# A block with convolution, pooling, gated branches and an MLP

A Trainium2 kernel in Tile, and a series of changes to it. Each change is traced through the code, then its result is given.

The kernel handles 2048 tokens in two blocks of 1024. Large products run as "octets", seven products over four weight quarters, each made of TensorE matmuls on F32R high and low parts that accumulate in "mm" PSUM tiles. The SP queue loads weights through "wr" tiles, ScalarE and VectorE split them and evacuate the sums, and intermediates such as `vd`, `ud` and `mxd` pass through DRAM tiles. Generators held in `Lane` objects trace convolution, pooling and statistics a few steps at a time whenever a unit calls `bg`. Tile orders every tile access by its data dependences, while `ordered` and `behind` add NoSync edges that keep the main line in sequence and hold background work behind it.

## The inputs

The reference program's inputs, by name, type and shape:

~~~text
x: float32 [1, 2048, 1024]
norm_mix_pre: float32 [1, 1024]
w_in: float32 [1, 1024, 3584]
pool_w: float32 [1, 4, 128, 128]
pool_scale: float32 [1, 512]
w_pool_out: float32 [1, 512, 1024]
conv_w: float32 [1, 31, 512]
conv_b: float32 [1, 512]
conv_ln_g: float32 [1, 512]
conv_ln_b: float32 [1, 512]
w_conv_out: float32 [1, 512, 1024]
w_o: float32 [1, 1024, 1024]
norm_mix_post: float32 [1, 1024]
norm_mlp_pre: float32 [1, 1024]
w_up: float32 [1, 1024, 4096]
w_down: float32 [1, 4096, 1024]
norm_mlp_post: float32 [1, 1024]
~~~

## The kernel

This version passes the check below. Parts that the changes do not touch are left out, as marked.

~~~python
from contextlib import ExitStack, contextmanager, nullcontext
import concourse.bass as bass
import concourse.tile as tile
from concourse import mybir
from concourse._compat import with_exitstack
from concourse.masks import make_identity
F32 = mybir.dt.float32
F32R = mybir.dt.float32r
I32 = mybir.dt.int32
AF = mybir.ActivationFunctionType
ALU = mybir.AluOpType
NOSYNC = mybir.DependencyInfo(mybir.DependencyClass.NoSync, mybir.DependencyReason.SCHED_ONLY)
P = 128
D = 1024
SEQ = 2048
T = 512
TB = 1024
NB = SEQ // TB
DC = D // P
CPS = DC // 2
CW = 512
CC = CW // P
TAPS = 31
DFF = 4096
SLABS = DFF // D
WINDOWS = (2, 4, 8, 16)
HALO = 16
EPS = 1e-6
AHEAD = 260
URGENT = 1500
SQ = 2.0**-24
MAGIC = float(0x5F3759DF)
C_PRE = 0
C_PSC = 8
C_CB = 12
C_LG = 16
C_LB = 20
C_POST = 24
C_MPRE = 32
C_MPOST = 40
C_CNT = 48
C_CW = C_CNT + 4 * HALO
NCONST = C_CW + CC * TAPS
GLU, POOL, GA, GB = (((4, 2), (5, 3)), ((0, 1),), ((6, 8), (7, 9)), ((10, 12), (11, 13)))
IN_OCTS = GLU + POOL + GA + GB
START = ((0, 1), (0, 2), (1, 2), (1, 1), (0, 5), (0, 6), (0, 3), (0, 7))
START += ((1, 6), (0, 4), (1, 5), (1, 7), (1, 3), (1, 4))
ORDER = (1, 2, 6, 5, 7, 3, 4)
IDLE = (7, 5)
def f32(ap):
    return ap.bitcast(F32)
@with_exitstack
def block_kernel(
    ctx: ExitStack,
    tc: tile.TileContext,
    xt: bass.AP,
    w_in: bass.AP,
    w_pool: bass.AP,
    w_po: bass.AP,
    w_co: bass.AP,
    w_o: bass.AP,
# ... lines 62 to 65 left out
):
    nc = tc.nc
    def pool(name, bufs, stack=ctx, **kw):
        return stack.enter_context(tc.tile_pool(name=name, bufs=bufs, **kw))
    PS = dict(space=bass.MemoryType.PSUM)
    p_const = pool("const", 1)
    p_dram = pool("dram", 1, space=bass.MemoryType.DRAM)
    p_sm = pool("psm", 2)
    p_wr = pool("pwr", 4)
    p_ws = pool("pws", 2)
    p_wh = pool("pwh", 3)
    p_wl = pool("pwl", 3)
# ... lines 78 to 83 left out
    def mk(pl, tag, dt=F32, shape=(P, TB)):
        return pl.tile(list(shape), dt, tag=tag, name=nm(tag))
    def dram(tag, shape=(P, TB), dt=F32):
        return p_dram.tile(list(shape), dt, tag=nm(tag), name=nm(tag))
    def two(ap):
        return ap.rearrange("p (c t) -> p c t", c=2)
    def per_token(ap):
        return ap.unsqueeze(1).to_broadcast([P, 2, T])
    def add(o, a, b):
        return nc.vector.tensor_tensor(o, a, b, op=ALU.add)
    def sub(o, a, b):
        return nc.vector.tensor_tensor(o, a, b, op=ALU.subtract)
    def mul(o, a, b):
        return nc.vector.tensor_tensor(o, a, b, op=ALU.mult)
    def load(o, src):
        return nc.sync.dma_start(o, src)
    def aside(o, src):
        return nc.gpsimd.dma_start(o, src)
    def store(o, src):
        return nc.scalar.dma_start(o, src)
# ... lines 104 to 107 left out
    def ordered(i):
        to = marks.get(mybir.EngineType.PE)
        if to is not None:
            tc.add_manual_dep(i.ins, to.name, NOSYNC, reason="main line")
        return i
    class InOrder:
# ... lines 114 to 116 left out
        def skip(self):
            self.at = len(nc.cur_bb.bb.instructions)
        def __call__(self):
            for i in nc.cur_bb.bb.instructions[self.at :]:
                if i.engine in self.engines:
                    if i.engine in self.last:
                        tc.add_manual_dep(i, self.last[i.engine].name, NOSYNC, reason="in order")
# ... lines 124 to 126 left out
    def behind():
        traced = nc.cur_bb.bb.instructions
        last, at = traced[-1], dict(marks)
        yield
        start = next(k for k in reversed(range(len(traced))) if traced[k] is last) + 1
        for i in traced[start:]:
            to = at.get(i.engine, at.get(mybir.EngineType.PE))
            if to is not None:
                tc.add_manual_dep(i, to.name, NOSYNC, reason="background")
    cst = p_const.tile([P, NCONST], F32, tag="cst", name="cst")
    ident = p_const.tile([P, P], F32R, tag="ident", name="ident")
    ones = p_const.tile([P, P], F32R, tag="ones", name="ones")
    nc.gpsimd.memset(f32(ones), 1.0)
    inv_d = p_const.tile([P, 1], F32, tag="invd", name="inv_d")
    nc.gpsimd.memset(inv_d, 1.0 / D)
    inv_c = p_const.tile([P, 1], F32, tag="invc", name="inv_c")
    nc.gpsimd.memset(inv_c, 1.0 / CW)
    vd = [dram("vd", (P, TAPS - 1 + SEQ)) for _ in range(CC)]
    ud = [dram("ud", (P, HALO + SEQ)) for _ in range(CC)]
    def clear_halos():
        zero = mk(p_ws, "ws")[:, : TAPS - 1]
        nc.gpsimd.memset(zero, 0.0)
        for c in range(CC):
            aside(vd[c][:, : TAPS - 1], zero)
            aside(ud[c][:, :HALO], zero[:, :HALO])
# ... lines 152 to 159 left out
    fd, lod = {}, {}
    def col(i):
        return cst[:, i : i + 1]
    def split(src, pl, tag):
        hi = mk(pl, tag, F32R)
        lo = mk(pl, tag, F32R)
        nc.scalar.copy(hi, src)
        sub(lo, src, f32(hi))
        return hi, lo
    def split_w(src, n=TB, low=None, home=None):
        hi = mk(*(home or (p_wh, "wh")), F32R)
        lo = mk(*(home or (p_wl, "wl")), F32R)
        nc.scalar.copy(hi[:, :n], src[:, :n])
        if low is None:
            sub(lo[:, :n], src[:, :n], f32(hi[:, :n]))
        else:
            load(f32(lo), low)
        return hi, lo
    ahead = [AHEAD]
    def load_w(src, key):
        with tc.high_priority(offset=ahead[0]):
            raw = mk(p_wr, "wr")
            load(raw, src)
            known = kept.get((key, "low"))
            w = split_w(raw) if known is None else None
            if key is None:
                return w
        if w is None:
            with tc.high_priority(offset=260):
                w = split_w(raw, low=known)
        if known is None:
            kept[key, "low"] = dram("kept")
            later.append((kept[key, "low"], f32(w[1])))
        return w
# ... lines 194 to 199 left out
    def passes(n):
        order = [(0, k, p) for k in range(n - 1) for p in (0, 1)]
        order += [(1, k, 0) for k in range(n - 1)]
        return order + [(0, n - 1, 0), (0, n - 1, 1), (1, n - 1, 0)]
    def matmuls(ps, w, at, rhs, start=True, stop=True, main=True):
        order = passes(len(rhs))
        for n, (wp, k, xp) in enumerate(order):
            i = nc.tensor.matmul(
                ps,
                w[wp][:, (at + k) * P : (at + k + 1) * P],
                rhs[k][xp],
                start=start and n == 0,
                stop=stop and n == len(order) - 1,
                skip_group_check=True,
            )
            if main and n == 0:
                ordered(i)
        return i
    def psum(lab):
        return ps_mm.tile([P, TB], F32, tag="mm", name=nm(lab))
    def cell_rhs(cells):
        return [
            tuple(part[:, c * T : (c + 1) * T] for part in cell) for cell in cells for c in (0, 1)
        ]
    def product(ps, w, cells, start=True, stop=True):
        rhs = cell_rhs(cells)
        i = [matmuls(half_of(ps, q), w, 4 * q, rhs, start, stop) for q in (0, 1)]
        mark(i[1])
# ... lines 228 to 235 left out
        def get(q):
            if q not in raw:
                raw[q] = mk(p_wr, "wr")
                load(raw[q], src[q])
            return raw[q]
# ... lines 241 to 286 left out
    def token_parts(ops, raw, pl, tag, tmp, order=(1, 2, 5, 6, 3, 7, 4)):
# ... lines 288 to 291 left out
        J = (0, 1)
        B = [(0, 0), (1, 0)], [(0, 1), (1, 1)], [(2, 0), (3, 0)], [(2, 1), (3, 1)]
# ... lines 294 to 327 left out
        def need(self, i):
            while len(self.ops.get(i, ())) < 2:
                next(self.gen)
            return self.ops[i]
    class Octet:
# ... lines 333 to 343 left out
        def prepare(self, i):
            self.w[i] = self.weight(i)
        def run(self, i, then, bg):
            w, cells = self.w.pop(i, None) or self.weight(i), self.parts.need(i)
            if then is not None:
                self.parts.need(then)
            acc = {1: "x", 2: "z", 6: "x", 5: "y", 7: "x", 3: "y", 4: "x"}[i]
            if i in (1, 2, 5):
                self.ps[acc] = psum(self.lab)
            ps = self.ps[acc]
            product(ps, w, cells, start=i in (1, 2, 5), stop=i in (2, 3, 4))
            flush()
            if i == 1:
                self.s1 = self.held(ps)
                if self.s2 is not None:
                    self.sink(0, 0, self.s2, self.s1)
            elif i == 2 and self.s1 is None:
                self.s2 = self.held(ps)
            elif i == 2:
                self.sink(0, 0, ps, self.s1)
            elif i == 6:
                self.s6 = self.held(ps)
            elif i == 5:
                self.s5 = self.held(ps)
            elif i == 7:
                self.sink(1, 1, ps, self.s5)
            elif i == 3:
                self.sink(0, 1, ps, self.s6)
            else:
                self.sink(1, 0, ps, None)
            bg()
    LOOK, NORM = (4, 4, 4, 2, 2, 2, 2, 2, 2), (0, 1)
    class Plain:
# ... lines 377 to 379 left out
        def get(self, q):
            self.raw[q] = mk(p_wr, "wr")
            load(self.raw[q], self.src[q])
# ... lines 383 to 385 left out
        def weight(self, m, t, k):
# ... lines 387 to 392 left out
            if not t:
                kept[self.key, (1, 2, "21", 4)[q], "low"] = o = dram("kept")
                aside(o, f32(w[1]))
            return w
        def prepare(self, *job):
            self.w[job] = self.weight(*job)
        def run(self, job, then, bg):
            m, t, k = job
            w = self.w.pop(job, None) or self.weight(*job)
            cells = self.parts.need(self.part(job))
            if then is not None:
                self.parts.need(then)
            if k == 0:
                self.ps = psum(self.lab)
            product(self.ps, w, cells, start=k == 0, stop=k == 1)
            flush()
            bg()
            if k and t:
                self.sink(m, t, self.ps, None)
            elif k:
                self.block[m] = tr()
                mark(nc.scalar.copy(self.block[m], self.ps))
        def norm(self, m):
            o = self.block[m]
            mul(two(o), two(o), per_token(r0[0]))
            self.sink(m, 0, o, None)
    def run_first(o, p, bg, dve):
        jobs = [(o, (m, 1, k)) for m in (0, 1) for k in (0, 1)]
        jobs += [(p, i) for i in (5, 6, 3, 7, 4)]
        for n, (u, i) in enumerate(jobs[:-1]):
            v, j = jobs[min(n + LOOK[n], len(jobs) - 1)]
            u.run(i, v.part(j) if v is o else j, bg)
            if n in NORM:
                dve.skip()
                o.norm(NORM.index(n))
                dve()
    def run_octets(octets, bg, left=None):
        jobs = [(octets[k], i) for k, i in START]
        jobs += [(o, i) for o in octets[2:] for i in ORDER]
        if left is not None:
            jobs.insert(1, (left, 4))
        for n, (o, i) in enumerate(jobs):
            o.run(i, jobs[min(n + (2 if n > 3 else 1), len(jobs) - 1)][1], bg)
            if (o, i) == (octets[1], 1):
                o.raw.clear()
    G = T // P
    def small(tag, n, dt=F32):
        return mk(p_sm, tag, dt, (P, 2 * G))[:, :n]
    def root_acc(st, ss, inv_n, at=0, start=None, stop=True):
        for g in range(G):
            nc.tensor.matmul(
                st[:, at + g : at + g + 1], ss[:, g * P : (g + 1) * P], inv_n,
                start=start is None or (start and g == 0), stop=stop, skip_group_check=True,
            )
    def root_psum():
        return mk(ps_rb, "rb", F32, (P, T))
    def idle(n, tile, to=None):
        for k in range(n):
            i = nc.tensor.matmul(
                tile.rearrange("p (g q) -> p g q", g=G),
                ones, ones.unsqueeze(1).to_broadcast([P, G, P]), start=True, stop=True,
            ).ins
            if to is not None and k == 0:
                tc.add_manual_dep(i, to.name, NOSYNC, reason="in order")
        return tile
    def root_pe(*ss, inv_n):
        st = root_psum()
        for t, s in enumerate(ss):
            root_acc(st, s, inv_n, t * G)
        return st[:, : len(ss) * G]
    def root_dve(st, q=None):
# ... lines 464 to 496 left out
        return y
    def root_short(a, scale):
        n = a.shape[1]
        def sm(tag, dt=F32):
# ... lines 501 to 534 left out
    def spread_whole(y):
# ... lines 536 to 541 left out
        return rb
    def spread_pe(dg, w=None, order=False):
        rb = mk(ps_rb, "rb", F32, (P, T))
        if isinstance(dg, tuple):
# ... lines 546 to 563 left out
    def spread_steps(y, tmp, lag, got):
        halves = range(y.shape[1] // G)
        dgs = [spread_dve(y[:, t * G : (t + 1) * G], tmp) for t in halves]
        yield lag
        for t in halves:
            got(t, spread_pe(dgs[t]))
# ... lines 570 to 573 left out
    class Squares:
        def __init__(self, tmp):
            self.tmp, self.ss = tmp, None
        def add(self, src, scale=1.0, own=False):
            sq = src if own else mk(*self.tmp)
            nc.scalar.activation(sq, src, AF.Square, scale=scale)
            if self.ss is None:
                self.ss = sq
            else:
                add(self.ss, self.ss, sq)
        def total(self):
            o = self.ss[:, :T]
            add(o, o, self.ss[:, T:])
            return o
# ... lines 588 to 596 left out
    BIG, TR = (p_big, "big"), (p_tr, "tr")
    W = HALO + TB
    def tr(dt=F32):
        return mk(*TR, dt)
    nc.scalar.activation(small("s1", G), f32(ones)[:, :G], AF.Sigmoid)
# ... lines 602 to 604 left out
    def window(n=TB):
        return mk(p_v, "v", F32, (P, n))
    ORDER_X = tuple((c, t) for t in (0, 1) for c in (0, 1, 2, 3))
# ... lines 608 to 613 left out
        def get(c, t):
            if (c, t) not in kept:
                kept[c, t] = make(c, t)
            return kept[c, t]
# ... lines 618 to 683 left out
    def in_stats(b):
        r = mk(p_ss, "r", F32, (P, W))[:, :TB]
        for t in (0, 1):
            sq = Squares(TR)
            for c in range(CPS):
                x = tr()
                load(x, xt[b, c, t])
                yield 1
                sq.add(x)
            yield 1
            ss = sq.total()
            yield 3
            def got(_, rb):
                nc.scalar.copy(r[:, t * T : (t + 1) * T], rb)
            yield from inv_rms_steps([ss], inv_d, TR, 4, got)
        r_in[b] = r
    def input_parts(b, ops):
        x = load_x(b, {})
        r = r_in[b]
        def make(c, t):
            gained(x[c, t], x[c, t], C_PRE, c)
            mul(two(x[c, t]), two(x[c, t]), per_token(r[:, t * T : (t + 1) * T]))
            return x[c, t]
        yield from token_parts(ops, lazily(make), *BIG, TR)
# ... lines 708 to 733 left out
    def pool_in(b, parts):
        def sink(m, t, ps, s):
            o = block_out(ps, s)
            if o is ps:
                o = tr()
                mark(nc.scalar.copy(o, ps))
            for i in (0, 1):
                at = HALO + b * TB + t * T
                load(ud[2 * m + i][:, at : at + T], o[:, i * T : (i + 1) * T])
        return [Octet(w_in, 2, b, parts, sink, "pool", "sums")]
    def gate(b, parts, at, to, lab, keep):
        def one(u):
            def sink(m, t, ps, s):
                g = block_out(ps, s)
                o = tr() if g is ps else g
                mark(nc.scalar.activation(o, g, AF.Sigmoid))
                store(to[b, u + 2 * m, t], o)
            return Octet(w_in, at + u, b, parts, sink, lab, keep)
        return [one(0), one(1)]
    sums, done = {}, set()
    def conv_steps(b, groups, ahead=True):
        def get(c):
            v = window(TAPS - 1 + TB)
            load(v, vd[c][:, b * TB : b * TB + TAPS - 1 + TB])
            return v
        v = None
        for c in groups:
            if v is None:
                v = get(c)
                yield 1
            nv = None
            acc = mk(p_y, "y")
            for k in range(TAPS):
                wk = col(C_CW + c * TAPS + k)
                if k == 0:
                    nc.vector.tensor_scalar(
                        acc, v[:, :TB], wk, col(C_CB + c), op0=ALU.mult, op1=ALU.add
                    )
                else:
                    nc.vector.scalar_tensor_tensor(
                        acc, v[:, k : k + TB], wk, acc, op0=ALU.mult, op1=ALU.add
                    )
                if ahead and k == 15 and c != groups[-1]:
                    nv = get(c + 1)
                yield
            v = nv
            if c == 0:
                sums[b] = mk(p_ss, "sm")
                nc.vector.tensor_copy(sums[b], acc)
            else:
                add(sums[b], sums[b], acc)
            load(yd[b, c, 0], acc)
            yield
    def norm_steps(b, lag):
# ... lines 788 to 805 left out
        for c in range(CC):
# ... lines 807 to 809 left out
            load(yd[b, c, 0], y[c])
            sq = ss if c == 0 else tr()
            nc.scalar.activation(sq, y[c], AF.Square)
            if c % 2:
# ... lines 814 to 817 left out
        r = mk(p_ss, "r", F32, (P, W))[:, :TB]
        halves = [ss[:, t * T : (t + 1) * T] for t in (0, 1)]
        def got(t, rb):
            nc.scalar.copy(r[:, t * T : (t + 1) * T], rb)
        yield from inv_rms_steps(halves, inv_c, TR, lag, got)
        prefetch(0)
        yield 1
        sg = {}
        for c in range(CC + 1):
            if c < CC:
                if c + 1 < CC:
                    prefetch(c + 1)
                mul(y[c], y[c], r)
                sg[c] = tr()
                nc.scalar.activation(
                    sg[c], y[c], AF.Sigmoid, scale=col(C_LG + c), bias=col(C_LB + c)
                )
                nc.scalar.activation(
                    y[c], y[c], AF.Identity, scale=col(C_LG + c), bias=col(C_LB + c)
                )
            if c:
                mul(y[c - 1], y[c - 1], sg[c - 1])
                load(zd[b, c - 1, 0], y[c - 1])
            yield 1
    pw = [p_pw.tile([P, CW], F32R, tag=f"pw{i}", name=f"pw{i}") for i in (0, 1)]
    def pool_weight():
        raw = mk(p_wr, "wr")[:, :CW]
        load(raw, w_pool)
        nc.scalar.copy(pw[0], raw)
        sub(pw[1], raw, f32(pw[0]))
    def pool_steps(b, alone):
        def get(g):
            s, u = window(W), tr()
            load(s, ud[g][:, b * TB : b * TB + W])
            load(u, ud[g][:, HALO + b * TB : HALO + b * TB + TB])
            return s, u
        s, u = get(0)
        yield 1
        for g in range(CC):
            w, m = WINDOWS[g], 1
            while m < w:
                lo = HALO - (w - 2 * m)
                s2 = window(W) if alone or m in (2, 8) else mk(p_ss, "r", F32, (P, W))
                add(s2[:, lo:], s[:, lo:], s[:, lo - m : W - m])
                s, m = s2, 2 * m
                yield
            if b == 0:
                mul(
                    s[:, HALO : HALO + w],
                    s[:, HALO : HALO + w],
                    cst[:, C_CNT + g * HALO : C_CNT + g * HALO + w],
                )
            nc.vector.scalar_tensor_tensor(
                u, s[:, HALO:], 1.0 / w, u, op0=ALU.mult, op1=ALU.subtract
            )
            if g + 1 == CC:
                done.add(("windows", b))
            yield 1
            hl = split(u, *TR)
            if g + 1 < CC:
                s, u = get(g + 1)
            yield 2
            ps = psum("mix")
            for t in (0, 1):
                h = slice(t * T, (t + 1) * T)
                matmuls(ps[:, h], pw, g, [tuple(p[:, h] for p in hl)], main=False)
            o = tr()
            nc.scalar.activation(o, ps, AF.Copy, scale=col(C_PSC + g))
            yield
            load(mxd[b, g, 0], o)
            yield
    def cell_of(d, homes):
        hi, lo = (mk(*home, F32R) for home in homes)
        load(f32(lo), d)
        return hi, lo
    def parted(hi, lo):
        nc.scalar.copy(hi, f32(lo))
        sub(lo, f32(lo), f32(hi))
        return hi, lo
    def fetch(d, b):
        with tc.high_priority(offset=60):
            cells = [cell_of(d[b, c, 0], (BIG, BIG)) for c in range(CC)]
            return [parted(*c) for c in cells]
    def fetch_spread(d, b):
        homes = [BIG] * CC + [(p_ws, "ws")] * 2 + [TR] * 2
        cells = [cell_of(d[b, c, 0], (homes[c], homes[CC + c])) for c in range(CC)]
        return [parted(*c) for c in cells]
    def half(cells, t):
        return [tuple(p[:, t * T : (t + 1) * T] for p in hl) for hl in cells]
    def ahead_by_one(keys, fetch_one, n=1):
        coming = []
        for i, k in enumerate(keys):
            while len(coming) <= n and i + len(coming) < len(keys):
                coming.append(fetch_one(keys[i + len(coming)]))
            yield k, coming.pop(0)
    def branch_a(b, mixed, bg):
        def gate_of(k):
            sg = tr()
            with tc.high_priority(offset=150) if b else nullcontext():
                load(sg, sad[(b, *k)])
            return sg
        keys = [(c, t) for c in range(CPS) for t in (0, 1)]
        for (c, t), sg in ahead_by_one(keys, gate_of, 2):
            if t == 0:
                w = load_w(w_po[c], ("po", c))
            ps = psum("A")
            for q in (0, 1):
                i = matmuls(ps[:, q * T : (q + 1) * T], w, CC * q, half(mixed, t))
            mark(i)
            flush()
            with tc.high_priority(offset=URGENT):
                mark(mul(sg, ps, sg))
            load(mad[b, c, t], sg)
            bg()
    def merge(b, bg, made=none):
        z = fetch(zd, b)
        merged = {}
        def gate_of(k):
            sg, ma = tr(), tr()
            with tc.high_priority(offset=100) if b else nullcontext():
                load(sg, sbd[(b, *k)])
                load(ma, mad[(b, *k)])
            return sg, ma
        keys = [(c, t) for c in range(CPS) for t in (0, 1)]
        for (c, t), (sg, ma) in ahead_by_one(keys, gate_of, 1 + b):
            if t == 0:
                w = load_w(w_co[c], ("co", c))
            ps = psum("B")
            for q in (0, 1):
                i = matmuls(ps[:, q * T : (q + 1) * T], w, CC * q, half(z, t))
            mark(i)
            flush()
# ... lines 950 to 954 left out
            else:
                add(sg, sg, ma)
                merged[c, t] = split(sg, *BIG)
            bg()
        return merged
    q2, floors = {}, {}
    def out_proj(b, merged, halves, bg, made, early=none):
# ... lines 962 to 970 left out
        for ts in halves:
            sq = {t: Squares(TR) for t in ts}
            for c in range(CPS):
                ws = [load_w(w_o[c % 2, 2 * (c // 2) + i], ("wo", c, i)) for i in (0, 1)]
                for t in ts:
                    ps = psum("wo")
                    for i in (0, 1):
                        for k in (0, 1):
                            i_mm = matmuls(
                                ps[:, i * T : (i + 1) * T], ws[k], 4 * i,
                                cell_rhs([merged[2 * k + j, t] for j in (0, 1)]),
                                start=k == 0, stop=k == 1,
# ... lines 983 to 987 left out
                    gained(o[c, t], ps, C_POST, c)
                    bg()
                    if (c, t) == (1, 1):
                        early()
                    if chain is not None:
                        with behind():
                            if next(chain, 0) == 0 and c >= 2:
                                made(raw, 2)
            for t in ts:
                for c in range(CPS):
                    x[c, t] = mk(*BIG)
                    aside(x[c, t], xt[b, c, t])
            def roots(ts=ts, sq=sq):
                def got(k, rb):
                    rbs[ts[k]] = rb
                with tc.high_priority(offset=URGENT):
                    ss = [sq[t].total() for t in ts]
                if ts == halves[-1]:
                    yield 1
                with tc.high_priority(offset=URGENT):
                    st = root_pe(*ss, inv_n=inv_d)
                    y = root_dve(st)
                    g = spread_steps(y, None, 1, got)
                    next(g)
                yield 1
                drain(g)
            chain = roots()
        return chain
    WO = tuple((o, i) for i in ((1, 2),) for o in (0, 1) for i in (1, 2))
    WO += tuple((o, i) for i in (6, 7, 4, 5, 3) for o in (0, 1))
    def merged_parts(ops, cells):
        raw = lambda c, t: cells[c, t]
        t1, t2 = {}, {}
        def minus(a, b, home=TR):
            o = mk(*home)
            sub(o, a, b)
            return o
        def part(i, j, x):
            ops.setdefault(i, []).append(split(x, *BIG))
        J = (0, 1)
        for j in J:
# ... lines 1029 to 1054 left out
        def get(q):
            t = mk(p_wr, "wr")
            load(t, src[q])
            return t
# ... lines 1059 to 1080 left out
    def out_proj_2(b, cells, made):
# ... lines 1082 to 1117 left out
        STEPS, MADE = {(1, 4): 1, (0, 5): 2}, ((0, 3), (1, 3))
# ... lines 1119 to 1151 left out
    def mlp_scale(b, buf):
# ... lines 1153 to 1169 left out
        if b:
            f = floors[b] = p_const.tile([P, G], F32, tag="floor", name="floor")
# ... lines 1172 to 1176 left out
        q = p_const.tile([P, 2 * G], F32, tag=f"q{b}", name=f"q{b}")
# ... lines 1178 to 1181 left out
    def mlp_up(b, parts):
        def one(u):
            f, other = {}, {}
            late = (b and u >= 2) or u >= 4
            def fetch_other():
                h = u - SLABS
                for k, at in (
# ... lines 1189 to 1193 left out
            def sink(m, t, ps, s):
# ... lines 1195 to 1201 left out
                def keep(i, cell, how=load):
                    fd[b, u, i] = dram("fd")
                    how(fd[b, u, i], cell)
                if (m, t) != (0, 1) or not late:
                    keep((m, t), o, store)
                if b and (m, t) == (0, 0):
                    for k, d in other.items():
                        if k == "T4":
                            sub(d, d, other["T2"])
                        else:
                            sub(d, o, d)
                        keep(k, d, aside)
                if len(f) == 3 and (1, 0) not in f:
                    d = tr()
                    sub(d, f[1, 1], f[0, 1])
                    keep("t3", d)
                    if late:
                        sub(f[0, 1], f[0, 1], f[0, 0])
                        keep("t1", f[0, 1])
                    if late:
                        e = f["e"] = tr()
                        add(e, d, f[0, 0])
                        keep("t2", e)
                if late and (m, t) == (1, 0):
                    h = tr()
                    sub(h, o, f["e"])
                    keep("t4", h)
            o = Octet(w_up, u, b, parts, sink, "up", "sums" if u < 2 else None)
            return then(fetch_other, o, 2 if u == 1 else 1) if b else o
        return [one(u) for u in range(2 * SLABS)]
    def chain_of(*gens):
        for g in gens:
            yield from g
    class Lane:
        def __init__(self, rate, *gens):
            self.rate, self.gens, self.credit, self.wait = rate, list(gens), 0, 0
        def __call__(self):
            if self.wait:
                self.wait -= 1
                return
            self.credit += self.rate
            while self.credit >= 1 and self.gens:
                self.credit -= 1
                n = next(self.gens[0], 0)
                if n == 0:
                    self.gens.pop(0)
                    self.credit += 1
                elif n:
                    self.wait, self.credit = n - 1, 0
        def empty(self):
            with behind():
                for g in self.gens:
                    drain(g)
            self.gens = []
    lanes = []
    def bg():
        with behind():
            for lane in lanes:
                lane()
    def drain(gen):
        for _ in gen:
            pass
    def empty():
        for lane in lanes:
            lane.empty()
        lanes.clear()
    def run(*octets, **left):
        run_octets([o for group in octets for o in group], bg, **left)
    ahead[0] = 45
# ... lines 1271 to 1277 left out
    def opening():
        act = InOrder(mybir.EngineType.Activation)
        idle(20, root_psum())
        with tc.high_priority(offset=URGENT):
            parts.step()
            o1.prepare(0, 0, 0)
            parts.need(("u", 0))
            parts.need(("u", 1))
            o1.prepare(0, 0, 1)
            n0.squares()
            o1.prepare(1, 0, 0)
            n1.squares()
        dve()
        o1.run((0, 0, 0), None, none)
        o1.run((0, 0, 1), None, none)
        with tc.high_priority(offset=URGENT):
            n0.sums()
            n0.root()
            o1.prepare(1, 0, 1)
            act()
            o2.prepare(1)
        dve()
        o1.run((1, 0, 0), None, none)
        with tc.high_priority(offset=URGENT):
            n0.spread()
            n1.sums()
            cells0(0, 0), cells0(1, 0)
            parts.need(1)
            n1.root()
        r0[0] = n0.r
        dve()
        o1.run((1, 0, 1), None, none)
        with tc.high_priority(offset=URGENT):
            cells0(2, 0), cells0(3, 0)
            parts.need(2)
            o2.prepare(2)
        dve()
        o2.run(1, None, none)
        with tc.high_priority(offset=URGENT):
            n1.spread()
            cells0(0, 1), cells0(1, 1)
            parts.need(8)
        dve()
        o2.run(2, None, none)
        dve.skip()
        with tc.high_priority(offset=URGENT):
            cells0(2, 1), cells0(3, 1)
            parts.need(3)
        dve()
    opening()
    with behind():
        clear_halos()
    tail = Lane(1.9, conv_steps(0, (0,)))
    stats = Lane(1, in_stats(1))
    def then(f, o, at=4):
        was = o.run
        def run(i, *a):
            was(i, *a)
            if i == at:
                f()
        o.run = run
        return o
    def after_glu():
        ahead[0] = AHEAD
        lanes.append(tail)
    def more():
        pool_weight()
        tail.gens.append(chain_of(pool_steps(0, True), conv_steps(0, (1, 2, 3), False)))
        tail.rate = 3
    pi = pool_in(0, parts)[0]
    run_first(o1, then(lambda: lanes.append(stats), then(after_glu, o2, 6)), bg, dve)
    run(
        [then(more, pi)],
        gate(0, parts, 3, sad, "ga", "lows"),
        gate(0, parts, 5, sbd, "gb", "sums"),
        left=o2,
    )
    stats.empty()
    rest = tail.gens
    mixed = fetch(mxd, 0)
    parts = Parts(lambda ops: input_parts(1, ops))
    lanes.clear()
    branch_a(0, mixed, parts.step)
    def marked(gen, k):
        yield from gen
        done.add(k)
    def behind_all(gen, *ks):
        while not done.issuperset(ks):
            yield 1
        yield from gen
    rest = [marked(chain_of(*rest), "conv")]
    lanes += [Lane(4, *rest, marked(norm_steps(0, 1), "norm"))]
    def parting():
        lanes[0].rate = 2.2
    def pooling():
        lanes[0].rate = 2.8
        lanes.append(Lane(1.7, pool_steps(1, False)))
        lanes.append(Lane(1.5, behind_all(conv_steps(1, (0, 1, 2, 3)), "conv", ("windows", 1))))
    pi = pool_in(1, parts)[0]
    g1 = glu(1, parts), gate(1, parts, 3, sad, "ga", "lows")
    run(
        [then(pooling, then(parting, pi, 5))],
        g1[0],
        g1[1],
        gate(1, parts, 5, sbd, "gb", "sums"),
    )
    conv1 = lanes.pop()
    empty()
    conv1.rate = 0.5
    lanes.append(conv1)
    merged = merge(0, bg)
    fetched = []
    conv1.rate = 6
# ... lines 1391 to 1411 left out
        def get(s, o, home):
            t = home()
            (load if part == 1 else aside)(t, w_down[2 * s + o, part - 1])
            return t
# ... lines 1416 to 1450 left out
    LAST = SLABS - 1
    SHARED, ALONE = (5, 6, 3, 7), (4,)
    FO = (p_fo, "fo")
# ... lines 1454 to 1457 left out
    def weight_down(i, s, o, home=None):
        def get(q):
            t = mk(p_wr, "wr")
            load(t, w_down[2 * s + o, q] if isinstance(q, int) else wsum[s, o])
            return t
# ... lines 1463 to 1469 left out
        with tc.high_priority(offset=AHEAD):
# ... lines 1471 to 1478 left out
            return split_w(get({1: 0, 2: 1, 4: 3}[i]), home=home)
    def token_cells(s, i, b, home=TR, hi_home=BIG):
        ready = s >= 2 or (b and s)
        a, m = {
# ... lines 1483 to 1555 left out
        def fetch(self, cells):
            for c in cells:
                self.x[c] = mk(*BIG)
                load(self.x[c], x1d[self.b, c, self.t])
# ... lines 1560 to 1597 left out
    HT = T // 2
    HG = G // 2
# ... lines 1600 to 1709 left out
    END = jobs[-SLABS:]
    FILL = (0, SHARED[-1], 0)
# ... lines 1712 to 1727 left out
    LEVEL = ORDER
    def level_weight(part, p, n):
        with tc.high_priority(offset=AHEAD):
            t = mk(p_wr, "wr")
            o = {1: 2 * n, 2: 2 * (n + 2), 4: 2 * (n + 2) + 1}.get(p)
            load(t, level[part, p, n] if o is None else w_down[o, part - 1])
            return split_w(t)
# ... lines 1735 to 1742 left out
    def level_loads(part, p, homes, units=range(SLABS)):
        with tc.high_priority(offset=AHEAD):
            los = [mk(*homes, F32R) for _ in units]
            for u, lo in zip(units, los):
                load(f32(lo), level_cell(part, p, u))
        return los
    def level_cells():
        def get(u, which):
            b, v = {22: (1, u + SLABS), 12: (1, u), 11: (0, u), 21: (0, u + SLABS)}[which]
            t = mk(*(BIG if u % 2 else FO))
            aside(t, fd[b, v, (1, 0)])
            return t
# ... lines 1755 to 1757 left out
        NEED = (22, 12, 11, 21)
# ... lines 1759 to 1782 left out
    def level_parts(los, sooner=AHEAD):
        with tc.high_priority(offset=sooner):
            return [parted(mk(*BIG, F32R), lo) for lo in los]
    sums_of, taken_of = {}, {}
    def level_product(p, w, cells):
# ... lines 1788 to 1798 left out
        with tc.high_priority(offset=AHEAD):
# ... lines 1800 to 1804 left out
            else:
                of, k = {2: (1, (0, 0)), 7: (5, (1, 1)), 3: (6, (0, 1))}[p]
                c00[k] = taken_of[of]
                mark(add(c00[k], ps, c00[k]))
        bg()
    def level_half(p, n, w, cells):
        a = {1: "x", 2: "z", 6: "x", 7: "x", 4: "x", 5: "y", 3: "y"}[p]
        if p in (1, 2, 5) and n == 0:
            sums_of[a] = psum("down")
        ps = sums_of[a]
        product(
            ps, w, cells, start=p in (1, 2, 5) and n == 0, stop=p in (2, 4, 3) and n == 1
        )
        if n:
# ... lines 1819 to 1821 left out
            if p in (2, 3, 7, 4):
                fin[k[1], 0].ready[k[0]] = c00[k]
        bg()
    cells = {}
    merged = Parts(lambda ops: merged_parts(ops, cells))
# ... lines 1827 to 1829 left out
            merged.step()
    cells.update(merge(1, none, made))
    parts = Parts(lambda ops: token_parts(ops, lambda c, t: parts.raw(c, t), *BIG, TR))
    chain = out_proj_2(1, merged, parts.some)
    lanes += [Lane(1, chain)]
    filler()
    octs = mlp_up(1, parts)
    then(lambda: lanes.extend([Lane(1, chain_of(level_weights(1, 0, fo), level_weights(1, 1, fo), scales()))]), octs[1], 1)
    got = []
    then(lambda: got.append(level_loads(1, LEVEL[0], BIG)), octs[-1], 5)
    then(lambda: got.append(level_loads(1, LEVEL[1], BIG)), octs[-1], 3)
    then(lambda: got.append(level_parts(got.pop(0), 40)), octs[-1], 7)
    run(octs)
    empty()
    coming = got
    w = [level_weight(1, LEVEL[0], k) for k in (0, 1)]
    here, coming = coming[0], coming[1:]
    for n, p in enumerate(LEVEL):
        with behind():
            if n + 1 < len(LEVEL):
                following = [level_weight(1, LEVEL[n + 1], k) for k in (0, 1)]
                there = level_parts(coming.pop(0))
            else:
                following = [weight_down(jobs[0][1], jobs[0][0], o) for o in (0, 1)]
            if n + 2 < len(LEVEL):
                coming.append(level_loads(1, LEVEL[n + 2], (BIG, TR, BIG, TR, BIG)[n]))
            else:
                coming.append(token_cells(*jobs[n + 2 - len(LEVEL)], BIG))
        level_product(p, w, here)
        w, here = following, there
    HALVES = [(p, n) for p in LEVEL for n in (0, 1)]
    at = next(n for n, job in enumerate(jobs) if job[1] in ALONE)
    PREPARE = (0, 3, 0)
    items = jobs[:at] + HALVES + jobs[at:]
    loads, split_of, weights = {}, {}, {}
    def loads_at(n):
        if n < len(items) and n not in loads:
            loads[n] = True
            if len(items[n]) == 3:
                split_of[n] = token_cells(*items[n], BIG if n < 4 else TR)
            else:
                p, h = items[n]
                loads[n] = level_loads(2, p, BIG if n % 4 < 2 else TR, range(2 * h, 2 * h + 2))
    def parts_at(n):
        if n < len(items) and len(items[n]) == 2 and n not in split_of:
# ... lines 1875 to 1934 left out
def kernel(**inputs):
# ... lines 1936 to 1939 left out
    def tiles(w):
        k, m = w.shape
        return w.reshape(k // P, P, m // P, P).transpose(2, 1, 0, 3)
    def pairs(w):
        return tiles(w).reshape(4, 2, P, 4, P).transpose(0, 2, 1, 3, 4)
    def cols(w):
        return w.reshape(-1, P).T
    def octets(w, which):
        t = tiles(w)
        o = [
            [t[2 * pair[m] : 2 * pair[m] + 2, :, 4 * k : 4 * k + 4] for m in (0, 1) for k in (0, 1)]
            for pair in which
        ]
        return np.stack([np.stack(q) for q in o]).transpose(0, 1, 3, 2, 4, 5).reshape(-1, 4, P, D)
    counts = np.stack(
        [w / np.minimum(np.arange(1, HALO + 1, dtype=np.float32), w) for w in WINDOWS]
    ).astype(np.float32)
    params = np.concatenate(
        [
# ... lines 1959 to 1963 left out
            cols(g["norm_mix_post"]),
            cols(g["norm_mlp_pre"]),
            cols(g["norm_mlp_post"]),
            np.broadcast_to(counts.reshape(1, -1), (P, 4 * HALO)),
            g["conv_w"].reshape(TAPS, CC, P).transpose(2, 1, 0).reshape(P, CC * TAPS),
        ],
        axis=1,
    )
    up_octs = [(4 * s + e, 4 * s + 2 + e) for s in range(SLABS) for e in (0, 1)]
    arrays = {
        "xt": g["x"].reshape(NB, 2, T, CPS, 2, P).transpose(0, 3, 1, 5, 4, 2).reshape(NB, CPS, 2, P, TB),
        "w_in": octets(g["w_in"], IN_OCTS),
        "w_pool": g["pool_w"].transpose(1, 0, 2).reshape(P, CW),
        "w_po": pairs(g["w_pool_out"]).reshape(4, P, D),
        "w_co": pairs(g["w_conv_out"]).reshape(4, P, D),
        "w_o": octets(g["w_o"], ((0, 2), (1, 3))),
        "w_up": octets(g["w_up"], up_octs),
        "w_down": np.concatenate([octets(w, ((0, 2), (1, 3))) for w in g["w_down"].reshape(4, D, D)]),
        "params": params,
    }
    arrays = {k: np.ascontiguousarray(a) for k, a in arrays.items()}
    nc = bacc.Bacc("TRN2", target_bir_lowering=False, num_devices=1, dynamic_dma_scratch_size=1024)
    args = [nc.dram_tensor(k, a.shape, F32, kind="ExternalInput").ap() for k, a in arrays.items()]
    args.append(nc.dram_tensor("out", (NB, CPS, 2, P, TB), F32, kind="ExternalOutput").ap())
    with tile.TileContext(nc) as tc:
        block_kernel(tc, *args)
    r = run_bass_kernel_spmd(nc, [arrays], core_ids=[0])
    y = np.asarray(r.results[0]["out"]).reshape(NB, CPS, 2, P, 2, T)
    return y.transpose(0, 2, 5, 1, 4, 3).reshape(1, SEQ, D)
~~~

## The check

Each version is built for the chip and then run in the instruction-level simulator with its race detector on. The run must end, and the outputs must be finite and agree with the reference within bounds. A version can fail by a data race (a PSUM bank conflict among them), a semaphore race, a deadlock, NaN or inf, wrong values, a read of memory that it has not written, or a refusal by the build. The simulator fills memory that was never written with NaN and refuses most reads of bytes that still belong to an earlier tile. Tile gives a tile its slot at its first write; tiles of one tag take their slots in the order in which the code first writes them, while other ready work may be reordered; a deadlock over slots is found when the kernel is built.

## Change 1, to the kernel above

This one passes the check and is taken as given; a later change starts from it.

~~~diff
--- before.py
+++ after.py
@@ -426,15 +426,19 @@
                 dve.skip()
                 o.norm(NORM.index(n))
                 dve()
-    def run_octets(octets, bg, left=None):
-        jobs = [(octets[k], i) for k, i in START]
-        jobs += [(o, i) for o in octets[2:] for i in ORDER]
+    def run_octets(octets, bg, left=None, start=START):
+        jobs = [(octets[k], i) for k, i in start]
+        jobs += [(o, i) for k, o in enumerate(octets) for i in ORDER if (k, i) not in start]
         if left is not None:
             jobs.insert(1, (left, 4))
+        clear = {
+            max(jobs.index((octets[k], i)) for i in (1, 2) if (k, i) in start): octets[k]
+            for k in (1, 2) if (k, 2) in start
+        }
         for n, (o, i) in enumerate(jobs):
             o.run(i, jobs[min(n + (2 if n > 3 else 1), len(jobs) - 1)][1], bg)
-            if (o, i) == (octets[1], 1):
-                o.raw.clear()
+            if n in clear:
+                clear[n].raw.clear()
     G = T // P
     def small(tag, n, dt=F32):
         return mk(p_sm, tag, dt, (P, 2 * G))[:, :n]
~~~

## Change 2, to the kernel above

This one passes the check and is taken as given; some later changes start from it.

~~~diff
--- before.py
+++ after.py
@@ -1002,9 +1002,6 @@
                     rbs[ts[k]] = rb
                 with tc.high_priority(offset=URGENT):
                     ss = [sq[t].total() for t in ts]
-                if ts == halves[-1]:
-                    yield 1
-                with tc.high_priority(offset=URGENT):
                     st = root_pe(*ss, inv_n=inv_d)
                     y = root_dve(st)
                     g = spread_steps(y, None, 1, got)
@@ -1325,8 +1322,7 @@
             parts.need(3)
         dve()
     opening()
-    with behind():
-        clear_halos()
+    clear_halos()
     tail = Lane(1.9, conv_steps(0, (0,)))
     stats = Lane(1, in_stats(1))
     def then(f, o, at=4):
~~~

## Change 3, on top of change 1

~~~diff
--- before.py
+++ after.py
@@ -429,8 +429,6 @@
     def run_octets(octets, bg, left=None, start=START):
         jobs = [(octets[k], i) for k, i in start]
         jobs += [(o, i) for k, o in enumerate(octets) for i in ORDER if (k, i) not in start]
-        if left is not None:
-            jobs.insert(1, (left, 4))
         clear = {
             max(jobs.index((octets[k], i)) for i in (1, 2) if (k, i) in start): octets[k]
             for k in (1, 2) if (k, 2) in start
@@ -1329,8 +1327,7 @@
             parts.need(3)
         dve()
     opening()
-    with behind():
-        clear_halos()
+    clear_halos()
     tail = Lane(1.9, conv_steps(0, (0,)))
     stats = Lane(1, in_stats(1))
     def then(f, o, at=4):
~~~

The change removes the insertion of `(left, 4)` from `run_octets`, while the caller still passes `left=o2`, and traces `clear_halos` outside `behind()`. Two things are to be checked: whether unit 4 of `o2` is still run somewhere, so that its "x" sum is completed and its (1, 0) sink is called, and whether `in_stats(1)`, hooked to that unit, sets `r_in[1]` before `input_parts(1)`.

`run_first` loops over `jobs[:-1]`, and its last job is `(p, 4)`, so it stops after unit 7 of `o2`. The removed `jobs.insert(1, (left, 4))` was what ran that unit. `left` is now an unused argument. In `Octet.run` only unit 4 reaches `self.sink(1, 0, ps, None)`, so the "x" sum of `o2` lacks its last product and the m = 1, t = 0 quarter is never handed on.

The hook `lanes.append(stats)` stands on unit 4 as well and never fires. `stats.empty()` after the run still drains the lane's own `gens`, so `in_stats(1)` is traced whole before `input_parts(1, ops)` starts. `r_in[1]` is set; this place holds.

The missing quarter is the m = 1 factor in 512 tokens of the GLU output for the two 128-channel chunks of `o2`. `conv_steps(0, (1, 2, 3), False)` loads 30 + 1024 columns of `vd[c]`. The 30 halo columns were zeroed by `clear_halos()`, but for chunk 2 the first 512 columns after them have no writer. The load takes never-written memory, NaN in the simulator, into the convolution.

Verdict: it produces NaN or inf.

Result: the version produced NaN or inf.

~~~text
NonfiniteError: vd_6_91 has 65536 nan elements, 48.57685009487666%
~~~

## Change 4, on top of change 2

~~~diff
--- before.py
+++ after.py
@@ -840,11 +840,42 @@
                 load(zd[b, c - 1, 0], y[c - 1])
             yield 1
     pw = [p_pw.tile([P, CW], F32R, tag=f"pw{i}", name=f"pw{i}") for i in (0, 1)]
+    wpd = [dram("wpd") for _ in range(CPS)]
     def pool_weight():
         raw = mk(p_wr, "wr")[:, :CW]
         load(raw, w_pool)
+        yield 2
+        for g in range(CC):
+            at = slice(g * P, (g + 1) * P)
+            nc.scalar.activation(raw[:, at], raw[:, at], AF.Copy, scale=col(C_PSC + g))
         nc.scalar.copy(pw[0], raw)
         sub(pw[1], raw, f32(pw[0]))
+        yield
+    def pool_weights():
+        def get(g):
+            t = tr()
+            load(t, w_po[g])
+            return t
+        t = get(0)
+        yield 1
+        for g in range(CC):
+            w = split(t, *TR)
+            if g + 1 < CC:
+                t = get(g + 1)
+            yield 1
+            ps = psum("mix")
+            for h in (0, 1):
+                h = slice(h * T, (h + 1) * T)
+                matmuls(ps[:, h], pw, g, [tuple(p[:, h] for p in w)], main=False)
+            o = tr()
+            nc.scalar.copy(o, ps)
+            yield 1
+            for c in range(CPS):
+                aside(
+                    wpd[c].rearrange("p (q k m) -> p q k m", q=2, k=CC)[:, :, g],
+                    o[:, 2 * c * P : 2 * (c + 1) * P].rearrange("p (q m) -> p q m", q=2),
+                )
+            yield
     def pool_steps(b, alone):
         def get(g):
             s, u = window(W), tr()
@@ -873,19 +904,10 @@
             if g + 1 == CC:
                 done.add(("windows", b))
             yield 1
-            hl = split(u, *TR)
+            load(mxd[b, g, 0], u)
             if g + 1 < CC:
                 s, u = get(g + 1)
             yield 2
-            ps = psum("mix")
-            for t in (0, 1):
-                h = slice(t * T, (t + 1) * T)
-                matmuls(ps[:, h], pw, g, [tuple(p[:, h] for p in hl)], main=False)
-            o = tr()
-            nc.scalar.activation(o, ps, AF.Copy, scale=col(C_PSC + g))
-            yield
-            load(mxd[b, g, 0], o)
-            yield
     def cell_of(d, homes):
         hi, lo = (mk(*home, F32R) for home in homes)
         load(f32(lo), d)
@@ -919,7 +941,7 @@
         keys = [(c, t) for c in range(CPS) for t in (0, 1)]
         for (c, t), sg in ahead_by_one(keys, gate_of, 2):
             if t == 0:
-                w = load_w(w_po[c], ("po", c))
+                w = load_w(wpd[c], ("po", c))
             ps = psum("A")
             for q in (0, 1):
                 i = matmuls(ps[:, q * T : (q + 1) * T], w, CC * q, half(mixed, t))
@@ -1337,8 +1359,11 @@
         ahead[0] = AHEAD
         lanes.append(tail)
     def more():
-        pool_weight()
-        tail.gens.append(chain_of(pool_steps(0, True), conv_steps(0, (1, 2, 3), False)))
+        tail.gens.append(
+            chain_of(
+                pool_weight(), pool_steps(0, True), pool_weights(), conv_steps(0, (1, 2, 3), False)
+            )
+        )
         tail.rate = 3
     pi = pool_in(0, parts)[0]
     run_first(o1, then(lambda: lanes.append(stats), then(after_glu, o2, 6)), bg, dve)
@@ -1969,8 +1994,8 @@
     arrays = {
         "xt": g["x"].reshape(NB, 2, T, CPS, 2, P).transpose(0, 3, 1, 5, 4, 2).reshape(NB, CPS, 2, P, TB),
         "w_in": octets(g["w_in"], IN_OCTS),
-        "w_pool": g["pool_w"].transpose(1, 0, 2).reshape(P, CW),
-        "w_po": pairs(g["w_pool_out"]).reshape(4, P, D),
+        "w_pool": g["pool_w"].transpose(2, 0, 1).reshape(P, CW),
+        "w_po": g["w_pool_out"].reshape(CC, P, D),
         "w_co": pairs(g["w_conv_out"]).reshape(4, P, D),
         "w_o": octets(g["w_o"], ((0, 2), (1, 3))),
         "w_up": octets(g["w_up"], up_octs),
~~~

The change folds the scaled pool weight into `w_po`, writing `wpd` from `pool_weights` placed after `pool_steps(0, True)` in the `tail` chain, and stores `u` in `mxd` unmixed. Two things are to be checked: whether `pool_weights` has been stepped through all four groups before `branch_a(0, ...)` loads `wpd`, and whether its "tr" tiles can get slots beside those of the octets' sinks and `stats`.

`tail` gets 13 `bg` calls at rate 1.9 before `more`: the first ends at `yield 1`, and the other twelve make 22 of the 32 remaining steps of `conv_steps(0, (0,))`. After `more`, 25 calls are left: four of `octets[1]` and 3 × 7. At rate 3 the last ten steps end in call 4, which starts `pool_weight`; its `yield 2` skips call 5, and call 6 enters `pool_steps`. A non-zero yield discards the credit, so the four windows take calls 7 to 20. Call 21 runs `get(0)`, 22 splits group 0, 23 multiplies it, 24 writes it and splits group 1, and 25 multiplies group 1.

The lanes are then cleared, `rest` keeps the chain, and `branch_a` steps only `parts.step`. `load_w(wpd[c], ("po", c))` is traced with groups 1, 2 and 3 unwritten.

On "tr", a group takes `t`, its split pair, the next `t` and `o`. The old mixing took `u`, a pair, the next `u` and `o`, and the two generators are chained, so the lane's peak stays five. Three quarters of `wpd` are read unwritten.

Verdict: it produces NaN or inf.

Result: the version produced NaN or inf.

~~~text
NonfiniteError: wpd_196_213 has 98304 nan elements, 75%
~~~

## Change 5, on top of change 2

~~~diff
--- before.py
+++ after.py
@@ -840,11 +840,42 @@
                 load(zd[b, c - 1, 0], y[c - 1])
             yield 1
     pw = [p_pw.tile([P, CW], F32R, tag=f"pw{i}", name=f"pw{i}") for i in (0, 1)]
+    wpd = [dram("wpd") for _ in range(CPS)]
     def pool_weight():
         raw = mk(p_wr, "wr")[:, :CW]
         load(raw, w_pool)
+        yield 2
+        for g in range(CC):
+            at = slice(g * P, (g + 1) * P)
+            nc.scalar.activation(raw[:, at], raw[:, at], AF.Copy, scale=col(C_PSC + g))
         nc.scalar.copy(pw[0], raw)
         sub(pw[1], raw, f32(pw[0]))
+        yield
+    def pool_weights():
+        def get(g):
+            t = tr()
+            load(t, w_po[g])
+            return t
+        t = get(0)
+        yield 1
+        for g in range(CC):
+            w = split(t, *TR)
+            if g + 1 < CC:
+                t = get(g + 1)
+            yield 1
+            ps = psum("mix")
+            for h in (0, 1):
+                h = slice(h * T, (h + 1) * T)
+                matmuls(ps[:, h], pw, g, [tuple(p[:, h] for p in w)], main=False)
+            o = tr()
+            nc.scalar.copy(o, ps)
+            yield
+            for c in range(CPS):
+                aside(
+                    wpd[c].rearrange("p (q k m) -> p q k m", q=2, k=CC)[:, :, g],
+                    o[:, 2 * c * P : 2 * (c + 1) * P].rearrange("p (q m) -> p q m", q=2),
+                )
+            yield
     def pool_steps(b, alone):
         def get(g):
             s, u = window(W), tr()
@@ -873,19 +904,10 @@
             if g + 1 == CC:
                 done.add(("windows", b))
             yield 1
-            hl = split(u, *TR)
+            load(mxd[b, g, 0], u)
             if g + 1 < CC:
                 s, u = get(g + 1)
             yield 2
-            ps = psum("mix")
-            for t in (0, 1):
-                h = slice(t * T, (t + 1) * T)
-                matmuls(ps[:, h], pw, g, [tuple(p[:, h] for p in hl)], main=False)
-            o = tr()
-            nc.scalar.activation(o, ps, AF.Copy, scale=col(C_PSC + g))
-            yield
-            load(mxd[b, g, 0], o)
-            yield
     def cell_of(d, homes):
         hi, lo = (mk(*home, F32R) for home in homes)
         load(f32(lo), d)
@@ -919,7 +941,7 @@
         keys = [(c, t) for c in range(CPS) for t in (0, 1)]
         for (c, t), sg in ahead_by_one(keys, gate_of, 2):
             if t == 0:
-                w = load_w(w_po[c], ("po", c))
+                w = load_w(wpd[c], ("po", c))
             ps = psum("A")
             for q in (0, 1):
                 i = matmuls(ps[:, q * T : (q + 1) * T], w, CC * q, half(mixed, t))
@@ -1337,8 +1359,11 @@
         ahead[0] = AHEAD
         lanes.append(tail)
     def more():
-        pool_weight()
-        tail.gens.append(chain_of(pool_steps(0, True), conv_steps(0, (1, 2, 3), False)))
+        tail.gens.append(
+            chain_of(
+                pool_weight(), pool_steps(0, True), pool_weights(), conv_steps(0, (1, 2, 3), False)
+            )
+        )
         tail.rate = 3
     pi = pool_in(0, parts)[0]
     run_first(o1, then(lambda: lanes.append(stats), then(after_glu, o2, 6)), bg, dve)
@@ -1969,8 +1994,8 @@
     arrays = {
         "xt": g["x"].reshape(NB, 2, T, CPS, 2, P).transpose(0, 3, 1, 5, 4, 2).reshape(NB, CPS, 2, P, TB),
         "w_in": octets(g["w_in"], IN_OCTS),
-        "w_pool": g["pool_w"].transpose(1, 0, 2).reshape(P, CW),
-        "w_po": pairs(g["w_pool_out"]).reshape(4, P, D),
+        "w_pool": g["pool_w"].transpose(2, 0, 1).reshape(P, CW),
+        "w_po": g["w_pool_out"].reshape(CC, P, D),
         "w_co": pairs(g["w_conv_out"]).reshape(4, P, D),
         "w_o": octets(g["w_o"], ((0, 2), (1, 3))),
         "w_up": octets(g["w_up"], up_octs),
~~~

The change folds the scaled pool weight into `w_po` through `pool_weights`, which follows `pool_steps(0, True)` in the `tail` chain and has a bare `yield` after its PSUM copy. Two things are to be checked: whether the steps left to `tail` before `lanes.clear()` carry `pool_weights` through its last group, so `branch_a(0, ...)` reads a full `wpd`, and whether its "tr" tiles always get slots.

`more` leaves 25 `bg` calls: units 5, 7, 3 and 4 of `octets[1]`, then 3 × 7. By then `tail` has had 13 calls at rate 1.9, which leave ten steps of `conv_steps(0, (0,))`. At rate 3 these end in call 4, which also starts `pool_weight`. Its `yield 2` idles call 5, and call 6 finishes it and enters `pool_steps`, whose non-zero yields discard credit, so the windows occupy calls 7 to 20. Call 21 runs `get(0)` and call 22 splits group 0. With the bare `yield` each later call multiplies a group, writes it and splits the next: calls 23, 24 and 25 write groups 0, 1 and 2.

Group 3 is split but not multiplied. `lanes.clear()` follows, `rest` resumes only after `branch_a(0, mixed, parts.step)`, and `stats.empty()` drains another lane. So `load_w(wpd[c], ("po", c))` reads the columns of k = 3 before any write.

On "tr", each group takes `t`, a split pair, the next `t` and `o`, five tiles; the old mixing in `pool_steps` also took five, and both sit in one chain. The unwritten quarter remains.

Verdict: it produces NaN or inf.

Result: the version produced NaN or inf.

~~~text
NonfiniteError: wpd_196_213 has 32768 nan elements, 25%
~~~

## Change 6, on top of change 2

~~~diff
--- before.py
+++ after.py
@@ -840,11 +840,42 @@
                 load(zd[b, c - 1, 0], y[c - 1])
             yield 1
     pw = [p_pw.tile([P, CW], F32R, tag=f"pw{i}", name=f"pw{i}") for i in (0, 1)]
+    wpd = [dram("wpd") for _ in range(CPS)]
     def pool_weight():
         raw = mk(p_wr, "wr")[:, :CW]
         load(raw, w_pool)
+        yield 2
+        for g in range(CC):
+            at = slice(g * P, (g + 1) * P)
+            nc.scalar.activation(raw[:, at], raw[:, at], AF.Copy, scale=col(C_PSC + g))
         nc.scalar.copy(pw[0], raw)
         sub(pw[1], raw, f32(pw[0]))
+        yield
+    def pool_weights():
+        def get(g):
+            t = tr()
+            load(t, w_po[g])
+            return t
+        t = get(0)
+        yield 2
+        for g in range(CC):
+            w = split(t, *TR)
+            if g + 1 < CC:
+                t = get(g + 1)
+            yield 2
+            ps = psum("mix")
+            for h in (0, 1):
+                h = slice(h * T, (h + 1) * T)
+                matmuls(ps[:, h], pw, g, [tuple(p[:, h] for p in w)], main=False)
+            o = tr()
+            nc.scalar.copy(o, ps)
+            yield 1
+            for c in range(CPS):
+                aside(
+                    wpd[c].rearrange("p (q k m) -> p q k m", q=2, k=CC)[:, :, g],
+                    o[:, 2 * c * P : 2 * (c + 1) * P].rearrange("p (q m) -> p q m", q=2),
+                )
+            yield
     def pool_steps(b, alone):
         def get(g):
             s, u = window(W), tr()
@@ -873,19 +904,10 @@
             if g + 1 == CC:
                 done.add(("windows", b))
             yield 1
-            hl = split(u, *TR)
+            load(mxd[b, g, 0], u)
             if g + 1 < CC:
                 s, u = get(g + 1)
             yield 2
-            ps = psum("mix")
-            for t in (0, 1):
-                h = slice(t * T, (t + 1) * T)
-                matmuls(ps[:, h], pw, g, [tuple(p[:, h] for p in hl)], main=False)
-            o = tr()
-            nc.scalar.activation(o, ps, AF.Copy, scale=col(C_PSC + g))
-            yield
-            load(mxd[b, g, 0], o)
-            yield
     def cell_of(d, homes):
         hi, lo = (mk(*home, F32R) for home in homes)
         load(f32(lo), d)
@@ -919,7 +941,7 @@
         keys = [(c, t) for c in range(CPS) for t in (0, 1)]
         for (c, t), sg in ahead_by_one(keys, gate_of, 2):
             if t == 0:
-                w = load_w(w_po[c], ("po", c))
+                w = load_w(wpd[c], ("po", c))
             ps = psum("A")
             for q in (0, 1):
                 i = matmuls(ps[:, q * T : (q + 1) * T], w, CC * q, half(mixed, t))
@@ -1325,6 +1347,7 @@
     clear_halos()
     tail = Lane(1.9, conv_steps(0, (0,)))
     stats = Lane(1, in_stats(1))
+    weighing = Lane(1, pool_weight(), pool_weights())
     def then(f, o, at=4):
         was = o.run
         def run(i, *a):
@@ -1337,7 +1360,7 @@
         ahead[0] = AHEAD
         lanes.append(tail)
     def more():
-        pool_weight()
+        lanes.append(weighing)
         tail.gens.append(chain_of(pool_steps(0, True), conv_steps(0, (1, 2, 3), False)))
         tail.rate = 3
     pi = pool_in(0, parts)[0]
~~~

The change folds the scaled pool weight into `w_po` in a separate lane, `weighing`, using "tr" tiles and writing `wpd`, and stores the windowed `u` in `mxd` unmixed. Two things are to be checked: whether `weighing` finishes all its groups in the `bg` calls between `more` and `lanes.clear()`, and whether its "tr" tiles can get and release slots beside those of `pool_steps`, `stats` and the sinks.

`weighing` joins after unit 4 of `pi`, with 25 `bg` calls left. At rate 1, `pool_weight` takes calls 1 to 3 and `get(0)` runs in call 4. Each group then has its split, an idle call, its product and its `aside` writes: group 0 is written in call 9, group 1 in 13, group 2 in 17 and group 3 in 21. `wpd` is complete before `lanes.clear()`.

Each "tr" tile of the lane has its last reader traced by call 21: `t` by its split, the pair by the matmuls, `o` by the four DMAs. None waits for `branch_a`.

What decides is the host arrays. `pool_w.transpose(1, 0, 2)` puts input channels on the partitions, as the old product with `u` needed. The new product contracts those partitions against `w_po`, so it sums over inputs instead of outputs, and `C_PSC`, formerly a scale on output channels, now multiplies input channels. `pairs` makes `w_po[g]` hold column blocks 2g and 2g + 1 of all four row blocks, while `pool_weights` takes it as row block g with all 1024 columns. The shapes agree, so finite but wrong weights reach `branch_a`.

Verdict: it gives wrong values.

Result: the version gave wrong values.

~~~text
output 0 (1, 2048, 1024): relative error 8.372e-01 (under 2e-2 is asked for); farthest at (0, 1062, 556): -2.5383262634277344 for 5.206731796264648
~~~
